# A change to a kernel

A Trainium2 kernel in Tile. Each change is traced through the code before it is run; then its result is given, and at the end why.

## The inputs

From the reference program:

~~~python
D_MODEL = 1024
BATCH = 1
SEQ = 2048
DEPTH = 1
DEC_BATCH = 1
DEC_SEQ = 64
PAST_LEN = 512
CHUNK = 64
D_PLE = 256
D_A = 1024
CONV_W = 3
H_B = 8
K_B = 128
V_B = 128
D_B = H_B * V_B
SPLIT_SIZES = (D_A, D_A, D_A, D_A, H_B * K_B, H_B * K_B, D_B, D_B, D_MODEL, D_MODEL)
N_IN = 4 * D_A + 2 * H_B * K_B + 2 * D_B + 2 * D_MODEL
EPS = 1e-6
QK_SCALE = K_B ** -0.5
kernel_name = 'hybrid_shortconv_hgrn2_stream_step'
_drawn_inputs = setup_inputs
def setup_inputs(seed: int = 0) -> dict:
    key = jax.random.key(seed)
    ks = jax.random.split(key, 20)
    nrm = jax.random.normal
    f32 = jnp.float32
    return {
        'x_prompt': nrm(ks[0], (BATCH, SEQ, D_MODEL), f32),
        'x_sample': nrm(ks[1], (DEC_BATCH, DEC_SEQ, D_MODEL), f32),
        'state_conv': nrm(ks[2], (DEPTH, DEC_BATCH, CONV_W - 1, D_A), f32),
        'state_hgrn': 0.5 * nrm(ks[3], (DEPTH, DEC_BATCH, H_B, K_B, V_B), f32),
        'p_prompt': nrm(ks[4], (DEPTH, BATCH, SEQ, D_PLE), f32),
        'p_sample': nrm(ks[5], (DEPTH, DEC_BATCH, DEC_SEQ, D_PLE), f32),
        'w_in': nrm(ks[6], (DEPTH, D_MODEL, N_IN), f32) * D_MODEL ** -0.5,
        'conv_w': nrm(ks[7], (DEPTH, CONV_W, D_A), f32) * CONV_W ** -0.5,
        'lb_raw': 0.1 * nrm(ks[8], (DEPTH + 1, H_B * K_B), f32),
        'g_pre': 1.0 + 0.05 * nrm(ks[9], (DEPTH, D_MODEL), f32),
        'g_onorm': 1.0 + 0.05 * nrm(ks[10], (DEPTH, D_B), f32),
        'w_a_out': nrm(ks[11], (DEPTH, D_A, D_MODEL), f32) * D_A ** -0.5,
        'w_b_out': nrm(ks[12], (DEPTH, D_B, D_MODEL), f32) * D_B ** -0.5,
        'w_o': nrm(ks[13], (DEPTH, D_MODEL, D_MODEL), f32) * D_MODEL ** -0.5,
        'g_post': 1.0 + 0.05 * nrm(ks[14], (DEPTH, D_MODEL), f32),
        'g_ple': 1.0 + 0.05 * nrm(ks[15], (DEPTH, D_MODEL), f32),
        'w_ple_gate': nrm(ks[16], (DEPTH, D_MODEL, D_MODEL), f32) * D_MODEL ** -0.5,
        'w_ple_proj': nrm(ks[17], (DEPTH, D_PLE, D_MODEL), f32) * D_PLE ** -0.5,
    }
def setup_inputs(seed=0):
    import zlib
    import numpy as np
    out = dict(_drawn_inputs(seed))
    spreads = {}
    factors = {'g_ple': 8.0}
    for name, (base, spread) in spreads.items():
        noise = np.random.default_rng([zlib.crc32(name.encode()), seed]).standard_normal(out[name].shape)
        drawn = base * np.exp(spread * noise) if base else spread * noise
        out[name] = __import__('jax').numpy.asarray(drawn.astype(out[name].dtype))
    for name, factor in factors.items():
        out[name] = (out[name] * factor).astype(out[name].dtype)
    return out
~~~

## The kernel

This version passes the check below. Parts that the changes do not touch are left out, as marked.

~~~python
from contextlib import ExitStack, nullcontext
from functools import partial
from itertools import zip_longest
import concourse.bass as bass
import concourse.tile as tile
from concourse import mybir
from concourse.masks import make_identity
from concourse._compat import with_exitstack
F32 = mybir.dt.float32
F32R = mybir.dt.float32r
I32 = mybir.dt.int32
AF = mybir.ActivationFunctionType
ALU = mybir.AluOpType
PSUM = bass.MemoryType.PSUM
DRAM = bass.MemoryType.DRAM
P = 128
D = 1024
KB = D // P
KH = KB // 2
NH = 8
CH = 64
SEQ = 2048
DEC = 64
TOK = SEQ + DEC
PLE = 256
EPS = 1e-6
QK_SCALE = 128 ** -0.5
VA, BA, CA, ZA, QQ, FF, IV, ZB, GA, GB = range(10)
W_A, W_B, W_O, W_G = 80, 88, 96, 104
CUT = 1344
BN = 704
HN = BN // 2
NB = TOK // BN
RING = 52
HALVES = 9
LEAD = 7
def plan():
    out = []
    for t0 in range(0, TOK, BN):
        runs, groups = [], []
        for lo, hi, sample in ((0, CUT, False), (CUT, CUT + DEC, True), (CUT + DEC, TOK, False)):
            a, b = max(lo, t0) - t0, min(hi, t0 + BN) - t0
            if a < b:
                runs.append((a, b - a, sample))
                for o in range(a, b, 2 * CH):
                    groups.append(dict(off=o, len=min(2 * CH, b - o), sample=sample, first=t0 + o == 0, end=o + 2 * CH >= b))
        npair = sum(g["len"] == 2 * CH for g in groups)
        assert all(g["len"] == 2 * CH for g in groups[:npair])
        parts = [groups[i : min(i + 4, npair)] for i in range(0, npair, 4)] + [[g] for g in groups[npair:]]
        halves = [dict(t0=t0 + o, off=o, n=HN) for o in (0, HN)]
        out.append(dict(t0=t0, n=BN, runs=runs, npair=npair, parts=parts, groups=groups, segs=halves, last=t0 + BN == TOK))
    return out
PRODUCTS = (
    ("a", "A11", "B11", True, False),
    ("c", "S3", "T3", True, False),
    ("d", "S1", "T1", True, False),
    ("b", "S2", "T2", True, True),
    ("a", "A12", "B21", False, True),
    ("c", "A22", "T4", False, True),
    ("d", "S4", "B22", False, True),
)
IN_TURN = (("A11", "B11"), ("A12", "B21"), ("S2", "T2"), ("S3", "T3"), ("A22", "T4"), ("S1", "T1"), ("S4", "B22"))
@with_exitstack
def hybrid_step(
# ... lines 65 to 72 left out
    hist0: bass.AP,
    s0: bass.AP,
    y_fm: bass.AP,
    conv_p: bass.AP,
    conv_s: bass.AP,
    hgrn_p: bass.AP,
    hgrn_s: bass.AP,
):
    nc = tc.nc
    V, A, G, T, SP = nc.vector, nc.scalar, nc.gpsimd, nc.tensor, nc.sync
    blocks = plan()
    NPART = max(len(b["parts"]) for b in blocks)
    const = ctx.enter_context(tc.tile_pool(name="const", bufs=1))
    wp = ctx.enter_context(tc.tile_pool(name="wp", bufs=4))
    ring = ctx.enter_context(tc.tile_pool(name="ring", bufs=RING))
    small = ctx.enter_context(tc.tile_pool(name="small", bufs=4))
    dram = ctx.enter_context(tc.tile_pool(name="dram", bufs=1, space=DRAM))
    psg = ctx.enter_context(tc.tile_pool(name="psg", bufs=5, space=PSUM))
    psa = ctx.enter_context(tc.tile_pool(name="psa", bufs=3, space=PSUM))
    uid = [0]
    def nm(s):
        uid[0] += 1
        return f"{s}_{uid[0]}"
    def rt(n=BN, dt=F32):
        t = ring.tile([P, BN + 4], dt, tag="r", name=nm("r"))
        return t if n is None else t[:, :n]
    def hf(n=HN):
        return ring.tile([P, HN], F32, tag="hf", name=nm("hf"), bufs=HALVES)[:, :n]
    def ps_attn():
        return psa.tile([P, 512], F32, tag="pa", name=nm("pa"))
    def ps_gemm():
        return psg.tile([P, 512], F32, tag="pg", name=nm("pg"))[:, :HN]
    def spill(kind, j):
        return dram.tile([P, BN], F32, tag=f"{kind}{j}", name=nm(kind), bufs=2)
    ident = const.tile([P, P], F32, tag="ident", name="ident")
    make_identity(nc, ident)
    ones = const.tile([P, 1], F32, tag="ones", name="ones")
    V.memset(ones, 1.0)
    mhalf = const.tile([P, 1], F32, tag="mhalf", name="mhalf")
    V.memset(mhalf, -0.5)
    vec = const.tile([P, 9, KB], F32, tag="vec", name="vec")
    g_pre, g_on, g_post, g_ple = (vec[:, i, :] for i in range(4))
    cw = [vec[:, 4 + i, :] for i in range(3)]
    caus = const.tile([P, P], I32, tag="caus", name="caus")
    keep = const.tile([P, BN], F32, tag="keep", name="keep")
    atts = [
        const.tile([P, max(len(b["parts"][i]) for b in blocks), P], F32, tag=f"att{i}", name=f"att{i}") for i in range(NPART)
    ]
    lbt = const.tile([P, 4, KB], F32, tag="lbt", name="lbt")
    lb, omlb, nomlb, tmp = (lbt[:, i, :] for i in range(4))
    lb0, lb1 = vec[:, 7, :], vec[:, 8, :]
    hist_p = const.tile([P, KB, 2], F32, tag="histp", name="hist_p")
    V.memset(hist_p, 0.0)
    hist_s = const.tile([P, KB, 2], F32, tag="hists", name="hist_s")
    states = [None] * NH
    def constants():
        tri = rt(P)
        G.memset(tri, 1.0)
        G.affine_select(
            out=tri, in_=tri, pattern=[[1, P]], compare_op=ALU.is_ge, fill=0.0, base=0, channel_multiplier=-1
        )
        V.tensor_copy(caus, tri)
        V.memset(keep, 1.0)
        V.memset(keep.rearrange("p (c t) -> p c t", t=CH)[:, :, 0:1], 0.0)
        for t in atts:
            V.memset(t, 0.0)
        V.tensor_tensor(tmp, lb0, lb1, ALU.max)
        V.tensor_tensor(lb, lb0, tmp, ALU.subtract)
        V.tensor_tensor(omlb, lb1, tmp, ALU.subtract)
        A.activation(lb, lb, AF.Exp)
        A.activation(omlb, omlb, AF.Exp)
        V.tensor_tensor(tmp, lb, omlb, ALU.add)
        V.reciprocal(tmp, tmp)
        V.tensor_tensor(lb, lb, tmp, ALU.mult)
        V.tensor_scalar(omlb, lb, -1.0, 1.0, ALU.mult, ALU.add)
        V.tensor_scalar(nomlb, lb, 1.0, -1.0, ALU.mult, ALU.add)
    def split(src, hi, lo):
        A.copy(hi, src)
        V.tensor_tensor(lo, src, hi.bitcast(F32), ALU.subtract)
    def split_rt(src):
        hi, lo = rt(dt=F32R), rt(dt=F32R)
        split(src, hi, lo)
        return hi, lo
    def load_raw(src):
        raw = wp.tile([P, 4, P], F32, tag="raw", name=nm("raw"), bufs=5)
        SP.dma_start(raw, src)
        return raw
    lows, turn = {}, [0]
    def low_tile():
        turn[0] += 1
        if turn[0] % 7 in (1, 3, 5):
            return sum_tile(F32R)
        return wp.tile([P, 4, P], F32R, tag="lo", name=nm("lo"))
    def sum_tile(dt=F32):
        return wp.tile([P, 4, P], dt, tag="s", name=nm("s"), bufs=3)
    def split_w(raw, key=None):
        hi = wp.tile([P, 4, P], F32R, tag="hi", name=nm("hi"))
        if key in lows:
            lo = low_tile()
            A.copy(hi, raw)
            SP.dma_start(lo.bitcast(F32), lows[key])
            return hi, lo
        lo = wp.tile([P, 4, P], F32R, tag="lo", name=nm("lo"))
        split(raw, hi, lo)
        if key is not None:
            lows[key] = dram.tile([P, 4, P], F32, tag=f"lo{key}", name=nm("low"), bufs=1)
            SP.dma_start(lows[key], lo.bitcast(F32))
        return hi, lo
    def load_w(idx):
        parts = []
        for half_ in range(2):
            raw = load_raw(w_blk[idx, half_])
            with tc.high_priority():
                parts.append(split_w(raw, (idx, half_)))
        return parts
    last, hooks = [None], []
    def placed():
        return tc.issue_after(last[0]) if last[0] is not None else nullcontext()
    def hook():
        if hooks:
            step = hooks.pop(0)
            if step is not None:
                step()
    def steps(gen, n):
        return lambda: run(gen, n)
    def run(gen, n=None):
        for i, _ in enumerate(gen):
            if n is not None and i + 1 == n:
                break
    sums = {}
    def keep_sum(name, i1, s):
        sums.setdefault(i1, {})[name] = dram.tile([P, 4, P], F32, tag=f"{name}_{i1}", name=nm(name), bufs=1)
        SP.dma_start(sums[i1][name], s)
        return split_w(s, (i1, name))
    def kept_w(i1, i2, name, anew=False):
        keys = dict(A11=(i1, 0), A12=(i1, 1), A22=(i2, 1))
        if name in keys:
            return split_w(load_raw(w_blk[keys[name]]), None if anew else keys[name])
        return split_w(load_raw(sums[i1][name]), (i1, name))
    def combined(i1, i2, first, ahead):
        with tc.high_priority() if ahead else nullcontext():
            if not first:
                return {n: kept_w(i1, i2, n) for _, n, _, _, _ in PRODUCTS}
            a11, a21, a22, a12 = (load_raw(w_blk[i, h]) for i, h in ((i1, 0), (i2, 0), (i2, 1), (i1, 1)))
            out = dict(A11=split_w(a11, (i1, 0)))
            def total(name, x, y, op):
                s = sum_tile()
                V.tensor_tensor(s, x, y, op)
                out[name] = keep_sum(name, i1, s)
                return s
# ... lines 223 to 229 left out
    def prepare_sums(*firsts):
        groups = [(idx + g, idx + KH + g) for idx in firsts for g in range(KH)]
        def tile_of(dt=F32):
            return rt(4 * P, dt).rearrange("p (k c) -> p k c", c=P)
        def load(i1, i2):
            out = [tile_of() for _ in range(4)]
            for t, (i, h) in zip(out, ((i1, 0), (i2, 0), (i2, 1), (i1, 1))):
                G.dma_start(t, w_blk[i, h])
            return out
        def keep(name, i1, s):
            sums.setdefault(i1, {})[name] = dram.tile([P, 4, P], F32, tag=f"{name}_{i1}", name=nm(name), bufs=1)
            lows[i1, name] = dram.tile([P, 4, P], F32, tag=f"lo{name}_{i1}", name=nm("low"), bufs=1)
            G.dma_start(sums[i1][name], s)
            lo = tile_of(F32R)
            split(s, lo, lo)
            G.dma_start(lows[i1, name], lo.bitcast(F32))
        nxt = load(*groups[0])
        yield
        for n, (i1, _) in enumerate(groups):
# ... lines 249 to 259 left out
            yield
    def sgroup(i1, i2, hc, sink, first, mid=None, by_k=False, ahead=True, between=None):
        w = combined(i1, i2, first, ahead)
        ps, got = {}, {}
        def product(n, ks):
            bank, block, operand, start, _ = PRODUCTS[n]
            if bank not in ps:
                ps[bank] = ps_gemm()
            hi, lo = w[block]
            for k in ks:
                xhi, xlo = hc[operand][k]
                add = partial(T.matmul, ps[bank], skip_group_check=not start)
                add(hi[:, k, :], xhi, start=start and k == 0, stop=False)
                add(hi[:, k, :], xlo, start=False, stop=False)
                last[0] = add(lo[:, k, :], xhi, start=False, stop=k == KH - 1).ins
# ... lines 275 to 301 left out
    def half(t, h):
        return t[:, h * HN : (h + 1) * HN]
    def whole(x, y):
        if y is None:
            return x
        t = hf()
        V.tensor_tensor(t, x, y, ALU.add)
        return t
    def into(dst, x, y):
        if y is None:
            A.copy(dst, x)
        else:
            V.tensor_tensor(dst, x, y, ALU.add)
    def narrow(src):
        one = rt(dt=F32R)
        split(src, half(one, 0), half(one, 1))
        return half(one, 0), half(one, 1)
    def operand_of(raw, name, k):
        (b11, b12), (b21, b22) = ([half(raw[i], h) for h in range(2)] for i in (k, k + KH))
        if name == "T2":
            V.tensor_tensor(b11, b12, b11, ALU.subtract)
            t = hf()
            V.tensor_tensor(t, b22, b11, ALU.subtract)
            V.tensor_tensor(b12, b22, b12, ALU.subtract)
            V.tensor_tensor(b21, b21, t, ALU.subtract)
            return narrow(t)
        return narrow(dict(B11=b11, B21=b21, T3=b12, T4=b21, T1=b11, B22=b22)[name])
    def in_turn(stages, operand):
        todo = [(st, n) for st in stages for n in range(7)]
        made = {0: operand}
        def prepare(i, k):
            if i < len(todo):
                st, n = todo[i]
                made.setdefault(i, []).append(operand_of(st["raw"], IN_TURN[n][1], k))
        for i, (st, n) in enumerate(todo):
# ... lines 337 to 339 left out
            for g in range(KH):
# ... lines 341 to 346 left out
                ps = st["bank"][g]
                add = partial(T.matmul, ps, skip_group_check=not start)
                for k in range(KH):
                    xhi, xlo = xs[k]
                    add(hi[:, k, :], xhi, start=start and k == 0, stop=False)
                    add(hi[:, k, :], xlo, start=False, stop=False)
                    last[0] = add(lo[:, k, :], xhi, start=False, stop=k == KH - 1).ins
                if n == 0:
                    st["mid"].append(rt())
                    with tc.high_priority():
                        A.copy(half(st["mid"][g], 0), ps)
                u2, p7 = half(st["mid"][g], 0), half(st["mid"][g], 1)
                if n == 1:
# ... lines 360 to 362 left out
                elif n == 3:
                    with tc.high_priority():
                        A.copy(p7, ps)
                elif n == 4:
                    st["sink"](g, 1, 0, u2, ps)
                elif n == 5:
                    p5 = hf()
                    with tc.high_priority():
                        A.copy(p5, ps)
                    V.tensor_tensor(p7, p7, p5, ALU.add)
                    st["sink"](g, 1, 1, u2, p7)
# ... lines 374 to 378 left out
    def mm3(ps, w, act, k, c):
        hi, lo = w[k // 4]
        xhi, xlo = act[k]
        T.matmul(ps, hi[:, k % 4, :], xhi[:, c], start=k == 0, stop=False)
        T.matmul(ps, hi[:, k % 4, :], xlo[:, c], start=False, stop=False)
        last[0] = T.matmul(ps, lo[:, k % 4, :], xhi[:, c], start=False, stop=k == KB - 1).ins
    def cols_of(s):
        return slice(s["off"], s["off"] + s["n"])
    def gemm(idx, act, segs):
        w = load_w(idx)
        outs = []
        for s in segs:
            ps = ps_gemm()
            for k in range(KB):
                mm3(ps, w, act, k, cols_of(s))
            outs.append(ps)
            hook()
        return outs
    def gemm_late(idxs, act, segs):
        ws = [load_w(i) for i in idxs]
        pss = [[ps_gemm() for _ in segs] for _ in idxs]
        for ks in (range(KB - 1), (KB - 1,)):
            with placed() if len(ks) == 1 else nullcontext():
                for row, w in zip(pss, ws):
                    for ps, s in zip(row, segs):
                        for k in ks:
                            mm3(ps, w, act, k, cols_of(s))
        return pss
    def gemm_by_k(idxs, act, segs):
        ws = [load_w(i) for i in idxs]
        pss = [[ps_gemm() for _ in segs] for _ in idxs]
        for k in range(KB):
            for row, w in zip(pss, ws):
                for ps, s in zip(row, segs):
                    mm3(ps, w, act, k, cols_of(s))
        return pss
    def gemms(idx0, act, segs, by_k=False):
        j0, j1 = 0, KB
        if len(segs) > 1:
            yield from gemm_late([idx0, idx0 + 1], act, segs)
            j0 = 2
        if by_k:
            j1 -= 2
        for j in range(j0, j1):
            yield gemm(idx0 + j, act, segs)
        if by_k:
            yield from gemm_by_k([idx0 + j for j in range(j1, KB)], act, segs)
    def tiles_of(n):
        return [(i, i * P, min(P, n - i * P)) for i in range((n + P - 1) // P)]
    def rstd_of(ms_ap, out_ap, scale):
        V.tensor_scalar(out_ap, ms_ap, scale, EPS, ALU.mult, ALU.add)
        shape = [out_ap.shape[0], out_ap.shape[1]]
        G.tensor_tensor(out_ap, out_ap, mhalf[: shape[0], :].to_broadcast(shape), ALU.pow)
    def cols_tile(n):
        return small.tile([P, (n + P - 1) // P], F32, tag=f"cols{n}", name=nm("cols"))
    def spread(cols, n):
        pb = ps_attn()
        with placed():
            for i, o, ln in tiles_of(n):
                T.matmul(
                    pb[:, o : o + ln], cols[:ln, i : i + 1].to_broadcast([ln, P]), ident[:ln, :ln], start=True, stop=True
                )
        return pb[:, :n]
    def spread_all(cols):
        rs = rt()
        for h in range(2):
            A.copy(half(rs, h), spread(cols[h], HN))
        return rs
    def col_rstd(acc, n):
        pc = ps_attn()
        cols = cols_tile(n)
        with placed():
            for i, o, ln in tiles_of(n):
                T.matmul(pc[:ln, i : i + 1], acc[:, o : o + ln], ones, start=True, stop=True)
        nf = n // P
        if nf:
            rstd_of(pc[:, :nf], cols[:, :nf], 1.0 / D)
        if n % P:
            rstd_of(pc[: n % P, nf : nf + 1], cols[: n % P, nf : nf + 1], 1.0 / D)
        return cols
    def rms(acc, out, segs):
        cols = [col_rstd(acc[:, cols_of(sg)], sg["n"]) for sg in segs]
        yield
        for sg, col in zip(segs, cols):
            A.copy(out[:, cols_of(sg)], spread(col, sg["n"]))
        yield
    def sum_squares(j, src, acc, n):
        if j == 0:
            A.activation(acc, src, AF.Square)
        else:
            sq = rt(n)
            A.activation(sq, src, AF.Square)
            V.tensor_tensor(acc, acc, sq, ALU.add)
    def load_x(bl, k):
        t = rt()
        G.dma_start(t, x_fm[k * P : (k + 1) * P, bl["t0"] : bl["t0"] + BN])
        return t
    def row_rstd(bl, out):
        out.extend(cols_tile(HN) for _ in bl["segs"])
        todo = [(cols, s["t0"] + o, i, ln) for cols, s in zip(out, bl["segs"]) for i, o, ln in tiles_of(HN)]
        nxt = []
        for n in range(0, len(todo) + 2, 2):
            now, nxt = nxt, []
            for cols, o, i, ln in todo[n : n + 2]:
                xts = [rt(512), rt(512)]
                for q, xt in enumerate(xts):
                    G.dma_start(xt[:ln], x_tok[o : o + ln, q * 512 : q * 512 + 512])
                nxt.append((cols, i, ln, xts))
            for cols, i, ln, xts in now:
                sc = small.tile([P, 2], F32, tag="ss2", name=nm("ss2"))
                for q, xt in enumerate(xts):
                    A.activation(xt[:ln], xt[:ln], AF.Square, accum_out=sc[:ln, q : q + 1])
                V.tensor_tensor(sc[:ln, 0:1], sc[:ln, 0:1], sc[:ln, 1:2], ALU.add)
                rstd_of(sc[:ln, 0:1], cols[:ln, i : i + 1], 1.0 / D)
            yield
    def operands(hc, rs, load):
        for i in range(KH):
            pair = []
            for k in (i, i + KH):
                xk = load(k)
                V.scalar_tensor_tensor(xk, xk, g_pre[:, k : k + 1], rs, ALU.mult, ALU.mult)
                pair.append(xk)
            (b11, b12), (b21, b22) = ([half(x, h) for h in range(2)] for x in pair)
            one = rt(dt=F32R)
            split(b11, half(one, 0), half(one, 1))
            hc["B11"].append((half(one, 0), half(one, 1)))
            s = rt()
            V.tensor_tensor(half(s, 1), b22, b12, ALU.subtract)
# ... lines 507 to 520 left out
    def new_operands():
        return {operand: [] for _, _, operand, _, _ in PRODUCTS}
    def gates(bl, hc, kept, first, between=None):
        for kind in (GA, GB):
            for j in range(0, KB, 2):
                outs = [rt(), rt()]
                def sink(c, h, x, y):
                    if c == 0:
                        A.activation(half(outs[0], h), whole(x, y), AF.Sigmoid)
                    else:
                        into(half(outs[1], h), x, y)
                        if h == 1:
                            A.activation(outs[1], outs[1], AF.Sigmoid)
                early = kind == GA and j == 0
                sgroup(kind * 8 + j, kind * 8 + j + 1, hc, sink, first, by_k=early, ahead=not (early and first), between=between)
                for q, t in enumerate(outs):
                    kept[kind, j + q] = spill(f"g{kind}_", j + q)
                    G.dma_start(kept[kind, j + q], t)
                yield
    def path_a(bl, hc, a, first, extra, ready=None):
        for j in range(KB):
            next(extra, None)
            n = bl["n"]
            pos = [r[0] + 2 * i for i, r in enumerate(bl["runs"])]
            hists = [hist_s if r[2] else hist_p for r in bl["runs"]]
            ct, u, conv = rt(), rt(None), rt()
            for q, hist in zip(pos, hists):
                G.tensor_copy(u[:, q : q + 2], hist[:, j, :])
            left = {}
            def times_u(h, v):
                for (o, ln, _), q in zip(bl["runs"], pos):
                    lo, hi = max(o, h * HN), min(o + ln, (h + 1) * HN)
                    if lo < hi:
                        V.tensor_tensor(
                            u[:, q + 2 + lo - o : q + 2 + hi - o], v[:, lo - h * HN : hi - h * HN], ct[:, lo:hi], ALU.mult
                        )
            def sink_u(c, h, x, y):
                if c == 1:
                    into(half(ct, h), x, y)
                    if h == 0:
                        times_u(0, left["v"])
                elif h == 0:
                    left["v"] = x
                else:
                    times_u(1, whole(x, y))
            sgroup(VA * 8 + j, CA * 8 + j, hc, sink_u, first)
            for (o, ln, _), q, hist in zip(bl["runs"], pos, hists):
                d = conv[:, o : o + ln]
                A.mul(d, u[:, q : q + ln], cw[0][:, j : j + 1])
                for w in (1, 2):
                    V.scalar_tensor_tensor(d, u[:, q + w : q + w + ln], cw[w][:, j : j + 1], d, ALU.mult, ALU.add)
                G.tensor_copy(hist[:, j, :], u[:, q + ln : q + ln + 2])
            z, b = rt(), rt()
            def sink_z(c, h, x, y):
                if c == 1:
                    into(half(b, h), x, y)
                else:
                    v = whole(x, y)
                    A.activation(half(z, h), v, AF.Sigmoid)
                    V.tensor_tensor(half(z, h), v, half(z, h), ALU.mult)
            if j == KB - 1 and ready is not None:
                ready()
            sgroup(ZA * 8 + j, BA * 8 + j, hc, sink_z, first)
            V.tensor_tensor(conv, conv, b, ALU.mult)
            V.tensor_tensor(conv, conv, z, ALU.mult)
            a.append(split_rt(conv) if first else conv)
    def chunks(t):
        return t.rearrange("p (c t) -> p c t", t=CH)
    def head_prep(bl, hc, hd, first):
        n, npair = bl["n"], bl["npair"]
        nch, np1 = n // CH, npair * P
        sf, qe, sq = rt(), rt(), rt()
        def sink_f(c, h, x, y):
            if c == 0:
                A.activation(half(sf, h), whole(x, y), AF.Sigmoid)
            else:
                into(half(qe, h), x, y)
        sgroup(FF * 8 + hd, QQ * 8 + hd, hc, sink_f, first)
        A.activation(sq, qe, AF.Sigmoid)
        lg, b, eq = rt(), rt(), rt()
        A.activation(lg, sf, AF.Ln, bias=lb[:, hd : hd + 1], scale=omlb[:, hd : hd + 1])
        V.scalar_tensor_tensor(qe, qe, QK_SCALE, sq, ALU.mult, ALU.mult)
        V.tensor_scalar(sf, sf, nomlb[:, hd : hd + 1], omlb[:, hd : hd + 1], ALU.mult, ALU.add)
        V.tensor_tensor_scan(b, keep[:, :n], lg, 0.0, ALU.mult, ALU.add)
        ref = chunks(b)[:, :, CH // 2 - 1 : CH // 2]
        V.tensor_tensor(chunks(lg), chunks(b), ref.to_broadcast([P, nch, CH]), ALU.subtract)
        qc = small.tile([P, 2, BN // CH], F32, tag="qc", name=nm("qc"))
        f, r = qc[:, 0, :nch], qc[:, 1, :nch]
        ka, kb, qx, vt, z = hf(), rt(), rt(), rt(), rt()
        def scaled(after):
            with tc.issue_after(after):
                A.activation(r, ref.rearrange("p c o -> p (c o)"), AF.Exp)
                A.activation(eq, lg, AF.Exp)
                A.activation(lg, lg, AF.Exp, scale=-1.0)
            V.tensor_tensor(f[:, 1:nch], r[:, 1:nch], chunks(eq)[:, : nch - 1, CH - 1], ALU.mult)
            V.tensor_copy(f[:, 0:1], r[:, 0:1])
            for g in bl["groups"]:
                if g["sample"]:
                    c = g["off"] // CH
                    V.tensor_copy(f[:, c : c + 1], r[:, c : c + 1])
            f1, f2 = f[:, 0 : 2 * npair : 2], f[:, 1 : 2 * npair : 2]
            ka3 = ka[:, : npair * CH].rearrange("p (g t) -> p g t", t=CH)
            kb1 = kb[:, :np1].rearrange("p (g c t) -> p g c t", c=2, t=CH)[:, :, 0, :]
            V.tensor_tensor(kb, sf, lg, ALU.mult)
            V.tensor_copy(ka3, kb1)
            V.tensor_tensor(kb1, ka3, f2.unsqueeze(2).to_broadcast([P, npair, CH]), ALU.mult)
            V.tensor_tensor(f2, f2, f1, ALU.mult)
            V.tensor_tensor(qe, qe, eq, ALU.mult)
            V.tensor_tensor(chunks(qx), chunks(qe), f.unsqueeze(2).to_broadcast([P, nch, CH]), ALU.mult)
        def sink_v(c, h, x, y):
            if c == 1:
                into(half(vt, h), x, y)
            else:
                v = whole(x, y)
                A.activation(half(z, h), v, AF.Sigmoid)
                V.tensor_tensor(half(z, h), v, half(z, h), ALU.mult)
        sgroup(ZB * 8 + hd, IV * 8 + hd, hc, sink_v, first, mid=scaled)
        return dict(eq=eq, f=f, ka=ka, kb=kb, qe=qe, qx=qx, vt=vt, z=z, last=bl["last"], carry=None)
    def cols3(t, nt):
        return t[:, : nt * P].rearrange("p (g c) -> p g c", c=P)
    def head_attn(ip, gs, d, hd):
        nt, ln = len(gs), gs[0]["len"]
        o0, n = gs[0]["off"], nt * ln
        qe, z, att = d["qe"], d["z"], atts[ip]
        def tile3():
            if nt == 1:
                return small.tile([P, 1, P], F32, tag="one", name=nm("one"), bufs=8)
            return cols3(rt(nt * P), nt)
        def keys(g):
            return d["kb"][:, g["off"] : g["off"] + ln]
        p_k, p_v = ps_attn(), ps_attn()
        with placed():
            for i, g in enumerate(gs):
                T.transpose(p_k[:ln, i * P : i * P + P], keys(g), ident)
            for i, g in enumerate(gs):
                T.transpose(p_v[:ln, i * P : i * P + P], d["vt"][:, g["off"] : g["off"] + ln], ident)
        kt, v = tile3(), tile3()
        A.copy(kt[:ln], cols3(p_k, nt)[:ln])
        A.copy(v[:ln], cols3(p_v, nt)[:ln])
        p_a = ps_attn()
        with placed():
            for i, g in enumerate(gs):
                o = g["off"]
                if nt > 1:
                    own, rows = d["ka"][:, o // 2 : o // 2 + P], P
                else:
                    own, rows = d["ka"][:, o // 2 : o // 2 + CH] if ln == P else keys(g), CH
                T.matmul(p_a[:rows, i * P : i * P + CH], own, qe[:, o : o + CH], start=True, stop=True)
                if ln == P:
                    T.matmul(p_a[:, i * P + CH : i * P + P], keys(g), qe[:, o + CH : o + P], start=True, stop=True)
        pa3 = cols3(p_a, nt)
        V.copy_predicated(att[:CH, :nt, :ln], caus[:CH, :ln].unsqueeze(1).to_broadcast([CH, nt, ln]), pa3[:CH, :, :ln])
        if ln == P:
            V.copy_predicated(att[CH:, :nt, CH:], caus[CH:, CH:].unsqueeze(1).to_broadcast([CH, nt, CH]), pa3[CH:, :, CH:])
        yield
        p_u = ps_attn()
        with placed():
            for i in range(nt):
                T.matmul(p_u[:, i * P : i * P + P], kt[:ln, i, :], v[:ln, i, :], start=True, stop=True)
        ss = tile3()
        prevs = []
        sample = gs[0]["sample"]
        if sample:
            cur = small.tile([P, P], F32, tag="s0", name=nm("s0"), bufs=2)
            G.dma_start(cur, s0[hd])
        else:
            cur = states[hd] if d["carry"] is None else d["carry"]
        for i, g in enumerate(gs):
            u = p_u[:, i * P : i * P + P]
            c = (g["off"] + ln) // CH - 1
            if g["first"]:
                prevs.append(None)
                V.tensor_copy(ss[:, i, :], u)
            else:
                prevs.append(cur)
                V.scalar_tensor_tensor(ss[:, i, :], cur, d["f"][:, c : c + 1], u, ALU.mult, ALU.add)
            cur = ss[:, i, :]
        if g["end"]:
            end = small.tile([P, P], F32, tag="state", name=nm("state"), bufs=NH + 2)
            V.tensor_scalar(end, cur, d["eq"][:, c * CH + CH - 1 : c * CH + CH], None, ALU.mult)
            if sample:
                G.dma_start(hgrn_s[hd], end)
            else:
                states[hd] = end
                if d["last"]:
                    G.dma_start(hgrn_p[hd], end)
        else:
            d["carry"] = cur
        yield
        p_o = ps_attn()
        with placed():
            for i, g in enumerate(gs):
                o = g["off"]
                dst = p_o[:ln, i * P : i * P + P]
                T.matmul(dst, att[:ln, i, :ln], v[:ln, i, :], start=True, stop=prevs[i] is None)
                if prevs[i] is not None:
                    T.matmul(dst, d["qx"][:, o : o + ln], prevs[i], start=False, stop=True)
        on = tile3()
        ms = small.tile([P, 4], F32, tag="ms", name=nm("ms"))
        po3 = cols3(p_o, nt)
        A.activation(on[:ln], po3[:ln], AF.Square)
        V.tensor_reduce(ms[:ln, :nt], on[:ln], axis=mybir.AxisListType.X, op=ALU.add)
        rstd_of(ms[:ln, :nt], ms[:ln, :nt], 1.0 / P)
        V.tensor_tensor(on[:ln], po3[:ln], ms[:ln, :nt].unsqueeze(2).to_broadcast([ln, nt, P]), ALU.mult)
        yield
        p_t = ps_attn()
        with placed():
            for i in range(nt):
                T.transpose(p_t[:, i * ln : i * ln + ln], on[:ln, i, :], ident[:ln, :ln])
        c = slice(o0, o0 + n)
        V.scalar_tensor_tensor(z[:, c], p_t[:, :n], g_on[:, hd : hd + 1], z[:, c], ALU.mult, ALU.mult)
        yield
    def path_b(bl, hc, first, kept, fills):
        def keep_z(hd, z):
            kept["o", hd] = spill("o", hd)
            G.dma_start(kept["o", hd], z)
        for hd in range(NH):
            d = head_prep(bl, hc, hd, first)
            next(fills, None)
            assert not hooks
            attn = [head_attn(i, gs, d, hd) for i, gs in enumerate(bl["parts"])]
            for step in range(4):
                hooks.extend(partial(next, g) for g in attn)
                if step == 2:
                    hooks.append(None)
            hooks.append(partial(keep_z, hd, d["z"]))
    def load_p(bl, queue):
        raws = [rt(), rt()]
        for k, raw in enumerate(raws):
            queue.dma_start(raw, p_fm[k * P : (k + 1) * P, bl["t0"] : bl["t0"] + BN])
        return raws
    def ple(bl, ph, kept):
        for j in range(KB):
            raw = wp.tile([P, 4, P], F32, tag="raw", name=nm("raw"), bufs=5)[:, :2, :]
            SP.dma_start(raw, w_ple[j])
            with tc.high_priority():
                hi = wp.tile([P, 4, P], F32R, tag="hi", name=nm("hi"))[:, :2, :]
                lo = wp.tile([P, 4, P], F32R, tag="lo", name=nm("lo"))[:, :2, :]
                split(raw, hi, lo)
            t = rt()
            for s in bl["segs"]:
                pp, c = ps_attn()[:, :HN], cols_of(s)
                for k, (xhi, xlo) in enumerate(ph):
                    T.matmul(pp, hi[:, k, :], xhi[:, c], start=k == 0, stop=False)
                    T.matmul(pp, hi[:, k, :], xlo[:, c], start=False, stop=False)
                    last[0] = T.matmul(pp, lo[:, k, :], xhi[:, c], start=False, stop=k == 1).ins
                with tc.high_priority():
                    A.copy(t[:, c], pp)
            kept["p", j] = spill("p", j)
            G.dma_start(kept["p", j], t)
            hook()
            yield
    def reload(d):
        t = rt()
        G.dma_start(t, d)
        return t
    def merge(bl, a, kept, extra):
        segs = bl["segs"]
        ob, m, mg, loaded = [], [], [], {}
        def fetch(kind, j):
            if j < KB:
                loaded[kind, j] = reload(kept[kind, j])
        fetch(GA, 0)
        fetch("o", 0)
        for j, pss in enumerate(gemms(W_A, a, segs)):
# ... lines 786 to 790 left out
            for s, ps in zip(segs, pss):
                V.tensor_tensor(sg[:, cols_of(s)], ps, sg[:, cols_of(s)], ALU.mult)
            m.append(sg)
            ob.append(split_rt(loaded.pop(("o", j))))
            if j % 2:
                next(extra, None)
        for j, pss in enumerate(gemms(W_B, ob, segs)):
            fetch(GB, j + 1)
            sg = loaded.pop((GB, j))
            for s, ps in zip(segs, pss):
                V.tensor_tensor(sg[:, cols_of(s)], ps, sg[:, cols_of(s)], ALU.mult)
            V.tensor_tensor(sg, sg, m[j], ALU.add)
            mg.append(split_rt(sg))
# ... lines 804 to 806 left out
    def merge_in_turn(a, kept, mg, made):
        ob, m = [], []
        def gated(v, x, y):
            V.tensor_tensor(v, whole(x, y), v, ALU.mult)
        def sink_a(g, c, h, x, y):
            gated(half(m[g + c * KH], h), x, y)
        def sink_b(g, c, h, x, y):
            j = g + c * KH
            gated(half(mg[j], h), x, y)
            V.tensor_tensor(half(mg[j], h), half(mg[j], h), half(m[j], h), ALU.add)
            made(j, h)
        def loads(idx, n):
            if (idx, n) in ((W_A, -1), (W_A, 0)):
                m.extend(reload(kept[GA, j]) for j in range(len(m), len(m) + KH))
            elif (idx, n) == (W_A, 2):
                ob.extend(reload(kept["o", j]) for j in range(KB))
            elif (idx, n) == (W_A, 5):
                mg.extend(reload(kept[GB, j]) for j in range(KB))
# ... lines 825 to 827 left out
        ], loads
    def final_out(segs, mg, xo, acc, by_k=False):
        for j, pss in enumerate(gemms(W_O, mg, segs, by_k)):
            if len(xo) <= j:
                xo.append(rt())
            for s, ps in zip(segs, pss):
                A.copy(xo[j][:, cols_of(s)], ps)
            c = slice(segs[0]["off"], segs[-1]["off"] + HN)
            sum_squares(j, xo[j][:, c], acc[:, c], len(segs) * HN)
            yield
    def out_in_turn(mg, xo, acc):
        xo.extend(rt() for _ in range(KB))
        begun = set()
        def sink(g, c, h, x, y):
            v = half(xo[g + c * KH], h)
            into(v, x, y)
            sum_squares(int(h in begun), v, half(acc, h), HN)
            begun.add(h)
        return dict(idx=W_O, raw=mg, sink=sink, anew=())
    def final_norm(bl, segs, xo, acc, h2, kept):
        c = slice(segs[0]["off"], segs[-1]["off"] + HN)
        n = len(segs) * HN
        acc2, rs, rs2 = rt(), rt(), rt()
        xks = []
        def fetch():
            j = len(xks)
            if j < KB:
                xks.append(rt())
                G.dma_start(xks[j][:, c], x_fm[j * P : (j + 1) * P, segs[0]["t0"] : segs[0]["t0"] + n])
# ... lines 857 to 859 left out
        for j in range(KB):
            fetch()
            xj = xo[j][:, c]
            V.scalar_tensor_tensor(xj, xj, g_post[:, j : j + 1], rs[:, c], ALU.mult, ALU.mult)
            V.tensor_tensor(xj, xj, xks[j][:, c], ALU.add)
            sum_squares(j, xj, acc2[:, c], n)
# ... lines 866 to 891 left out
    def spread_out(*plans):
        for counts in zip_longest(*(plan for _, plan in plans), fillvalue=0):
            todo = [(gen, n) for (gen, _), n in zip(plans, counts) if n]
            hooks.append((lambda todo=todo: [run(gen, n) for gen, n in todo]) if todo else None)
# ... lines 896 to 919 left out
    for bi, bl in enumerate(blocks):
# ... lines 921 to 926 left out
        cols, a_first = [], []
        rows = row_rstd(nxt, cols) if nxt else iter(())
        sums_ahead = prepare_sums(W_A, W_B) if first else prepare_sums(W_O) if bi == 1 else iter(())
        def side(rows, sums_):
            for j in range(KB):
                if j <= 3:
                    next(rows, None)
                if j >= 3:
                    next(sums_, None)
                yield
        def ready():
            a_first.extend(narrow(half(t, 0)) for t in a[:KH])
# ... lines 939 to 947 left out
            def made(j, h):
                if nxt:
                    if parts[j] is None:
                        parts[j] = rt(dt=F32R), rt(dt=F32R)
                    split(half(mg[j], h), *(half(t, h) for t in parts[j]))
# ... lines 953 to 987 left out
def kernel(**inputs):
# ... lines 989 to 992 left out
    def blocked(w):
        k, n = w.shape
        return w.reshape(k // P, P, n // P, P).transpose(2, 1, 0, 3)
    def tokens(prompt, sample):
        return np.concatenate([prompt[:CUT], sample, prompt[CUT:]], 0)
# ... lines 998 to 1001 left out
    rows = [i[k][0] for k in ("g_pre", "g_onorm", "g_post", "g_ple")] + list(i["conv_w"][0]) + list(i["lb_raw"])
# ... lines 1003 to 1011 left out
        s0=i["state_hgrn"][0, 0],
# ... lines 1013 to 1016 left out
    args = {k: nc.dram_tensor(k, a.shape, mybir.dt.from_np(a.dtype), kind="ExternalInput").ap() for k, a in arrays.items()}
    args |= {k: nc.dram_tensor(k, s, F32, kind="ExternalOutput").ap() for k, s in outs.items()}
# ... lines 1019 to 1027 left out
~~~

## The check

Each version is built for the chip and then run in the instruction-level simulator with its race detector on. The run must end, and the outputs must be finite and agree with the reference within bounds. A version can fail by a data race, a semaphore race, a deadlock, NaN or inf, wrong values, a read of memory that it has not written, or a refusal by the build. The simulator fills memory that was never written with NaN and refuses most reads of bytes that still belong to an earlier tile. Tile gives a tile its slot at its first write; tiles of one tag take their slots in the order in which the code first writes them, while other ready work may be reordered; a deadlock over slots is found when the kernel is built.

## Change 1, to the kernel above

~~~diff
--- before.py
+++ after.py
@@ -97,7 +97,7 @@
         t = ring.tile([P, BN + 4], dt, tag="r", name=nm("r"))
         return t if n is None else t[:, :n]
     def hf(n=HN):
-        return ring.tile([P, HN], F32, tag="hf", name=nm("hf"), bufs=HALVES)[:, :n]
+        return ring.tile([P, HN + 32], F32, tag="hf", name=nm("hf"), bufs=HALVES)[:, :n]
     def ps_attn():
         return psa.tile([P, 512], F32, tag="pa", name=nm("pa"))
     def ps_gemm():
@@ -125,6 +125,7 @@
     V.memset(hist_p, 0.0)
     hist_s = const.tile([P, KB, 2], F32, tag="hists", name="hist_s")
     states = [None] * NH
+    lone = [const.tile([P, 1, P], F32, tag=f"lone{i}", name=f"lone{i}") for i in range(3)]
     def constants():
         tri = rt(P)
         G.memset(tri, 1.0)
@@ -134,7 +135,7 @@
         V.tensor_copy(caus, tri)
         V.memset(keep, 1.0)
         V.memset(keep.rearrange("p (c t) -> p c t", t=CH)[:, :, 0:1], 0.0)
-        for t in atts:
+        for t in atts + lone:
             V.memset(t, 0.0)
         V.tensor_tensor(tmp, lb0, lb1, ALU.max)
         V.tensor_tensor(lb, lb0, tmp, ALU.subtract)
@@ -425,10 +426,10 @@
             yield from gemm_by_k([idx0 + j for j in range(j1, KB)], act, segs)
     def tiles_of(n):
         return [(i, i * P, min(P, n - i * P)) for i in range((n + P - 1) // P)]
-    def rstd_of(ms_ap, out_ap, scale):
+    def rstd_of(ms_ap, out_ap, scale, start=0):
         V.tensor_scalar(out_ap, ms_ap, scale, EPS, ALU.mult, ALU.add)
         shape = [out_ap.shape[0], out_ap.shape[1]]
-        G.tensor_tensor(out_ap, out_ap, mhalf[: shape[0], :].to_broadcast(shape), ALU.pow)
+        G.tensor_tensor(out_ap, out_ap, mhalf[start : start + shape[0], :].to_broadcast(shape), ALU.pow)
     def cols_tile(n):
         return small.tile([P, (n + P - 1) // P], F32, tag=f"cols{n}", name=nm("cols"))
     def spread(cols, n):
@@ -606,7 +607,7 @@
         V.tensor_tensor(chunks(lg), chunks(b), ref.to_broadcast([P, nch, CH]), ALU.subtract)
         qc = small.tile([P, 2, BN // CH], F32, tag="qc", name=nm("qc"))
         f, r = qc[:, 0, :nch], qc[:, 1, :nch]
-        ka, kb, qx, vt, z = hf(), rt(), rt(), rt(), rt()
+        ka, kb, qx, vt, z = hf(HN + 32), rt(), rt(), rt(), rt()
         def scaled(after):
             with tc.issue_after(after):
                 A.activation(r, ref.rearrange("p c o -> p (c o)"), AF.Exp)
@@ -642,46 +643,48 @@
         nt, ln = len(gs), gs[0]["len"]
         o0, n = gs[0]["off"], nt * ln
         qe, z, att = d["qe"], d["z"], atts[ip]
-        def tile3():
+        single = ln < P
+        assert nt == 1 or not single
+        rows = slice(P - ln, P)
+        def tile3(i=None):
+            if single and i is not None:
+                return lone[i]
             if nt == 1:
-                return small.tile([P, 1, P], F32, tag="one", name=nm("one"), bufs=8)
+                return small.tile([P, 1, P], F32, tag="one", name=nm("one"), bufs=5)
             return cols3(rt(nt * P), nt)
-        def keys(g):
-            return d["kb"][:, g["off"] : g["off"] + ln]
+        def cols(t, g):
+            end = g["off"] + ln
+            return t[:, end - P : end]
         p_k, p_v = ps_attn(), ps_attn()
         with placed():
             for i, g in enumerate(gs):
-                T.transpose(p_k[:ln, i * P : i * P + P], keys(g), ident)
+                T.transpose(p_k[:, i * P : i * P + P], cols(d["kb"], g), ident)
             for i, g in enumerate(gs):
-                T.transpose(p_v[:ln, i * P : i * P + P], d["vt"][:, g["off"] : g["off"] + ln], ident)
-        kt, v = tile3(), tile3()
-        A.copy(kt[:ln], cols3(p_k, nt)[:ln])
-        A.copy(v[:ln], cols3(p_v, nt)[:ln])
+                T.transpose(p_v[:, i * P : i * P + P], cols(d["vt"], g), ident)
+        kt, v = tile3(0), tile3(1)
+        A.copy(kt[rows], cols3(p_k, nt)[rows])
+        A.copy(v[rows], cols3(p_v, nt)[rows])
         p_a = ps_attn()
         with placed():
             for i, g in enumerate(gs):
                 o = g["off"]
-                if nt > 1:
-                    own, rows = d["ka"][:, o // 2 : o // 2 + P], P
-                else:
-                    own, rows = d["ka"][:, o // 2 : o // 2 + CH] if ln == P else keys(g), CH
-                T.matmul(p_a[:rows, i * P : i * P + CH], own, qe[:, o : o + CH], start=True, stop=True)
-                if ln == P:
-                    T.matmul(p_a[:, i * P + CH : i * P + P], keys(g), qe[:, o + CH : o + P], start=True, stop=True)
+                if not single:
+                    T.matmul(p_a[:, i * P : i * P + CH], d["ka"][:, o // 2 : o // 2 + P], qe[:, o : o + CH], start=True, stop=True)
+                T.matmul(p_a[:, i * P + CH : i * P + P], cols(d["kb"], g), qe[:, o + ln - CH : o + ln], start=True, stop=True)
         pa3 = cols3(p_a, nt)
-        V.copy_predicated(att[:CH, :nt, :ln], caus[:CH, :ln].unsqueeze(1).to_broadcast([CH, nt, ln]), pa3[:CH, :, :ln])
-        if ln == P:
-            V.copy_predicated(att[CH:, :nt, CH:], caus[CH:, CH:].unsqueeze(1).to_broadcast([CH, nt, CH]), pa3[CH:, :, CH:])
+        if not single:
+            V.copy_predicated(att[:CH, :nt], caus[:CH].unsqueeze(1).to_broadcast([CH, nt, P]), pa3[:CH])
+        V.copy_predicated(att[CH:, :nt, CH:], caus[CH:, CH:].unsqueeze(1).to_broadcast([CH, nt, CH]), pa3[CH:, :, CH:])
         yield
         p_u = ps_attn()
         with placed():
             for i in range(nt):
-                T.matmul(p_u[:, i * P : i * P + P], kt[:ln, i, :], v[:ln, i, :], start=True, stop=True)
+                T.matmul(p_u[:, i * P : i * P + P], kt[:, i, :], v[:, i, :], start=True, stop=True)
         ss = tile3()
         prevs = []
         sample = gs[0]["sample"]
         if sample:
-            cur = small.tile([P, P], F32, tag="s0", name=nm("s0"), bufs=2)
+            cur = small.tile([P, P], F32, tag="s0", name=nm("s0"), bufs=1)
             G.dma_start(cur, s0[hd])
         else:
             cur = states[hd] if d["carry"] is None else d["carry"]
@@ -696,7 +699,7 @@
                 V.scalar_tensor_tensor(ss[:, i, :], cur, d["f"][:, c : c + 1], u, ALU.mult, ALU.add)
             cur = ss[:, i, :]
         if g["end"]:
-            end = small.tile([P, P], F32, tag="state", name=nm("state"), bufs=NH + 2)
+            end = small.tile([P, P], F32, tag="state", name=nm("state"), bufs=NH + 1)
             V.tensor_scalar(end, cur, d["eq"][:, c * CH + CH - 1 : c * CH + CH], None, ALU.mult)
             if sample:
                 G.dma_start(hgrn_s[hd], end)
@@ -710,25 +713,24 @@
         p_o = ps_attn()
         with placed():
             for i, g in enumerate(gs):
-                o = g["off"]
-                dst = p_o[:ln, i * P : i * P + P]
-                T.matmul(dst, att[:ln, i, :ln], v[:ln, i, :], start=True, stop=prevs[i] is None)
+                dst = p_o[:, i * P : i * P + P]
+                T.matmul(dst, att[:, i, :], v[:, i, :], start=True, stop=prevs[i] is None)
                 if prevs[i] is not None:
-                    T.matmul(dst, d["qx"][:, o : o + ln], prevs[i], start=False, stop=True)
-        on = tile3()
+                    T.matmul(dst, cols(d["qx"], g), prevs[i], start=False, stop=True)
+        on = tile3(2)
         ms = small.tile([P, 4], F32, tag="ms", name=nm("ms"))
         po3 = cols3(p_o, nt)
-        A.activation(on[:ln], po3[:ln], AF.Square)
-        V.tensor_reduce(ms[:ln, :nt], on[:ln], axis=mybir.AxisListType.X, op=ALU.add)
-        rstd_of(ms[:ln, :nt], ms[:ln, :nt], 1.0 / P)
-        V.tensor_tensor(on[:ln], po3[:ln], ms[:ln, :nt].unsqueeze(2).to_broadcast([ln, nt, P]), ALU.mult)
+        A.activation(on[rows], po3[rows], AF.Square)
+        V.tensor_reduce(ms[rows, :nt], on[rows], axis=mybir.AxisListType.X, op=ALU.add)
+        rstd_of(ms[rows, :nt], ms[rows, :nt], 1.0 / P, P - ln)
+        V.tensor_tensor(on[rows], po3[rows], ms[rows, :nt].unsqueeze(2).to_broadcast([ln, nt, P]), ALU.mult)
         yield
         p_t = ps_attn()
         with placed():
             for i in range(nt):
-                T.transpose(p_t[:, i * ln : i * ln + ln], on[:ln, i, :], ident[:ln, :ln])
+                T.transpose(p_t[:, i * P : i * P + P], on[:, i, :], ident)
         c = slice(o0, o0 + n)
-        V.scalar_tensor_tensor(z[:, c], p_t[:, :n], g_on[:, hd : hd + 1], z[:, c], ALU.mult, ALU.mult)
+        V.scalar_tensor_tensor(z[:, c], p_t[:, P - ln : P - ln + n], g_on[:, hd : hd + 1], z[:, c], ALU.mult, ALU.mult)
         yield
     def path_b(bl, hc, first, kept, fills):
         def keep_z(hd, z):
~~~

### Trace

1. The hunks in order.
 - `hf`: tag "hf" tiles grow from 352 to 384 columns, 9 slots; the default view is still `[:, :352]`.
 - `lone`: three new const tiles [P, 1, P], zeroed in `constants`.
 - `rstd_of`: gains `start`, which shifts the partitions of `mhalf`.
 - `ka`: now `hf(HN + 32)`, 384 columns.
 - `head_attn` setup: new `single`, `rows`, `tile3(i)`, `cols`; "one" goes from 8 to 5 slots.
 - Transposes and copies: 128 columns wide, evacuated on `rows`.
 - Scores: `ka` is read 128 wide for every `ln == P` group; the single group uses `kb`.
 - Masked copies into `att`; `p_u` with all 128 partitions.
 - "s0" goes from 2 to 1 slot, "state" from 10 to 9.
 - `p_o` and `p_t`: full height, with the real rows at the top end; the norm works on `rows`, and the update of `z` reads `p_t` from column `P - ln`.

2. The shapes from `plan()`. TOK = 2112, BN = 704, so there are three blocks.
 - Block 0 has one run (0, 704): groups at 0, 128, 256, 384, 512 with length 128, and one at 640 with length 64.
 - Block 1 has run (0, 640) with five groups of 128, then sample run (640, 64).
 - Block 2 is like block 0.
 - So npair = 5 everywhere, and the parts are [0, 128, 256, 384], [512], [640]. Part 1 has nt = 1 and ln = 128; part 2 is the only single one.

3. Space. hf adds 9 × 32 × 4 = 1152 bytes per partition and lone adds 3 × 512 = 1536. "one" gives back 1536, "s0" 512, "state" 512. The net is +128 bytes, too small to pursue.

4. Are `lone` tiles written before they are read? `for t in atts + lone: V.memset(t, 0.0)` covers all 128 partitions. Later writes go only to partitions 64 to 127, through `kt[rows]`, `v[rows]` and `on[rows]`, with ln = 64. Partitions 0 to 63 stay zero, so `kt[:, i, :]` times `v[:, i, :]` sums only the 64 real tokens. Reuse by the next head is a tracked write after read. This place is sound.

5. The single group in columns. `cols(d["kb"], g)` is `[576:704]`. `V.tensor_tensor(kb, sf, lg, ALU.mult)` writes all 704 columns, so the extra 64 are defined. `vt` and `qx` are likewise written over all 704. In `p_a`, the matmul fills columns 64 to 127 on all 128 rows, and the only read is `pa3[CH:, :, CH:]`, so the unwritten columns 0 to 63 of that bank go unread. `atts[2]` is zero outside its lower right quarter, because part 2 is single in every block. The lower half of `p_o` is the wanted output; the upper half is finite and is never copied. `p_t[:, 64:128]` then lands in `z[:, 640:704]`. The arithmetic agrees with the old form.

6. Is `rstd_of(ms[rows, :nt], ..., P - ln)` consistent in partitions? For single, `out_ap` is partitions 64 to 127 and `mhalf[64:128]` matches it. For ln = 128, start is 0. The `pow` stays on the GpSimd engine with SBUF operands only, so no PSUM rule is touched.

7. Can the smaller tags block? "one" is first written per head as kt, v (part 1), ss (part 1), ss (part 2), on (part 1): five tiles. The next head's kt needs the previous kt, which is released after `p_u`. For "state" in block 1, head 0: eight old states plus the new `end` make nine; the sample `end` needs the old `states[0]`, whose last reader is part 0's `p_o` matmul. That matmul needs `att`, `v`, `qx` and the old state, and its PSUM slot comes back after part 0's ss. None of these needs the sample `end`, and other ready work may go ahead. "s0" is freed after part 2's `p_o`, one tile per head. No cycle appears, as far as the printed lines show; `sgroup`, which places the hooks, is partly left out.

8. The score matmul of part 1. The new line is `T.matmul(p_a[:, i * P : i * P + CH], d["ka"][:, o // 2 : o // 2 + P], qe[:, o : o + CH], ...)`, under `if not single`.
 - Part 0, first trip, o = 0: `ka[0:128]`. Middle, o = 256: `ka[128:256]`. Last, o = 384: `ka[192:320]`.
 - Part 1, o = 512: `ka[256:384]`.
 The old code gave part 1 `d["ka"][:, o // 2 : o // 2 + CH]`, which is 256 to 319. So the widened tile brings the slice within bounds; the question is who writes 320 to 383.

9. The writers of `ka`. `ka3 = ka[:, : npair * CH]` is 5 × 64 = 320 columns, and `V.tensor_copy(ka3, kb1)` is the only write; the next line only reads `ka3`. `ka` is created in `head_prep` and leaves only through the returned dict, and `head_attn` only reads it. No memset of `ka[:, 320:]` was added to `constants` or `scaled`, and a fresh tile is taken per head, so one could not be inherited. Columns 320 to 383 of this tile have no writer.

10. What lies there? The other callers use `hf()` with view `[:, :352]`. Columns 320 to 351 can therefore hold an earlier hf tile's bytes, or nothing. Columns 352 to 383 are written by no view of this tag and hold the NaN fill in a first use. Does the result matter? Those 64 stationary columns become rows 64 to 127 of `p_a[:, 0:64]`; `pa3[:CH]` and `pa3[CH:, :, CH:]` leave that corner out. So the numbers in the outputs would not change, but the matmul still takes the operand in, and the read itself breaks the check's rule on unwritten or foreign bytes. This occurs in block 0, head 0, on every schedule.

11. Weighing. The tags, the `lone` zeros and the shifted rows hold up. The one fault is the read of `ka[:, 320:384]` by part 1's score matmul: unwritten bytes, with the stale bytes of an earlier tile possible beside them. It does not depend on order. A NaN report on the way (the unread corner of `p_a`) is the next likeliest form, but the read is met first. The forecast is a refused read of memory that the tile never wrote.

Verdict before the run: it reads memory that it has not written, or goes out of bounds (chance of passing: 5 in 100).

### Result

The version read memory that it had not written, or went out of bounds.

~~~text
RuntimeError: Attempt to read data for sbuf tensor hf_177_686 (id: 154) accessed memory that's partially uninitialized
~~~

## Trying a fix

Steps 8 to 10 found this fault. The message names an `hf` tile in SBUF, partially uninitialized: it fits `ka`, the only tile of that tag viewed 384 wide, of which `ka3` fills 320 columns. A repair can give columns 320 to 383 a writer for every head's tile.

~~~diff
--- before.py
+++ after.py
@@ -625,4 +625,5 @@
             V.tensor_tensor(kb, sf, lg, ALU.mult)
             V.tensor_copy(ka3, kb1)
+            V.memset(ka[:, npair * CH :], 0.0)
             V.tensor_tensor(kb1, ka3, f2.unsqueeze(2).to_broadcast([P, npair, CH]), ALU.mult)
             V.tensor_tensor(f2, f2, f1, ALU.mult)
~~~

The copy writes `ka[:, :320]` and the memset writes the remaining 64 columns, so part 1's read of `ka[:, 256:384]` is fully defined and keeps its full height. The copy remains the tile's first write in program order, and no tile or byte is added. The zeros reach only the corner of `p_a` that no masked copy reads. The remaining risk is a later fault in the shifted rows, which the first message would have hidden. Chance of passing: 88 in 100.

The patched version passed the check.

The patched version passed, which bears out the missing writer of columns 320 to 383; it was not run on a chip. The memset gives those bytes a real writer, so it cures the read. It costs one more VectorE write of 64 columns per head and gives up no part of the change. The pass covers the smaller tags and shifted rows only together with the rest; no run tested them alone.

## Why change 1 failed

The rule that decides this is the checker's: an operand of a plain matmul may cover only bytes that the tile has written, whether or not the result is used. It comes from the check as stated and from the message. In the kernel before the change, the `nt == 1` branch took only `CH` columns of `ka` for part 1, 256 to 319, all of them written.

On a chip, not run, the stray columns would reach only rows 64 to 127 of `p_a[:, 0:64]`, which neither masked copy reads. By the code only the checker objects.

The trace in hindsight. Steps 8 and 9 decided it. The recounts agree: `ka[192:320]` for part 0's last trip, a net space change of +128 bytes, five "one" tiles per head, nine "state" slots. The result settles the doubt in step 11 over whether the read or a NaN report comes first: the read is reported. The patched version keeps the smaller tags, the `lone` tiles and the shifted `rstd_of`, which supports steps 3 to 7 in the simulator. Step 7 rested partly on `sgroup`, which is partly left out. No second fault was named.

To carry over. When a change widens an operand, compare the bytes that each use reads with the bytes that the tile's writers fill, even where the extra output is discarded. A larger tile only brings the slice within bounds; it does not write the added bytes.
